# A change to a kernel

A Trainium2 kernel in Tile. Each change is traced through the code before it is run; then its result is given, and at the end why.

## The inputs

From the reference program:

~~~python
D_MODEL = 2048
BATCH = 1
SEQ = 512
DEPTH = 1
D_MIX = D_MODEL
GLA_HEADS = 4
GLA_DK = 64
GLA_DV = 128
GLA_GATE_RANK = 16
GLA_GATE_NORMALIZER = 16.0
HGRN_HEADS = 4
HGRN_DK = 128
HGRN_DV = 128
MLA_HEADS = 8
MLA_Q_RANK = 512
MLA_KV_RANK = 512
MLA_NOPE = 128
MLA_ROPE = 64
MLA_DV = 128
ROPE_THETA = 10000.0
D_FF = -(-8 * D_MODEL // (3 * 256)) * 256
CHUNK = 64
Q_BLOCK = 128
EPS = 1e-6
IN_SIZES = (
    GLA_HEADS * GLA_DK,
    GLA_HEADS * GLA_DK,
    GLA_HEADS * GLA_DV,
    GLA_GATE_RANK,
    GLA_HEADS * GLA_DV,
    HGRN_HEADS * HGRN_DK,
    HGRN_HEADS * HGRN_DK,
    HGRN_HEADS * HGRN_DV,
    HGRN_HEADS * HGRN_DV,
    MLA_Q_RANK,
    MLA_KV_RANK,
    MLA_ROPE,
)
D_IN = sum(IN_SIZES)
kernel_name = "hybrid_gla_hgrn2_mla_sandwich_trunk"
_first_inputs = setup_inputs
_narrow_inputs = setup_inputs
~~~

The reference program's inputs, by name, type and shape:

~~~text
x: float32 [1, 512, 2048]
positions: int32 [1, 512]
attn_pre_norm: float32 [1, 2048]
w_in: float32 [1, 2048, 4688]
gla_gate_w2: float32 [1, 16, 256]
gla_gate_b: float32 [1, 256]
gla_out_norm: float32 [1, 128]
hgrn_lb_logits: float32 [1, 512]
hgrn_out_norm: float32 [1, 128]
mla_q_norm: float32 [1, 512]
mla_wq_b: float32 [1, 512, 1536]
mla_kv_norm: float32 [1, 512]
mla_wkv_b: float32 [1, 512, 2048]
mla_out_norm: float32 [1, 1024]
w_out: float32 [1, 2048, 2048]
attn_post_norm: float32 [1, 2048]
ffn_pre_norm: float32 [1, 2048]
w_gate: float32 [1, 2048, 5632]
w_up: float32 [1, 2048, 5632]
w_down: float32 [1, 5632, 2048]
ffn_post_norm: float32 [1, 2048]
~~~

## The kernel

This version passes the check below. Parts that the changes do not touch are left out, as marked.

~~~python
from contextlib import ExitStack
import numpy as np
import concourse.bass as bass
import concourse.tile as tile
from concourse import mybir
F32 = mybir.dt.float32
F32R = mybir.dt.float32r
I32 = mybir.dt.int32
U8 = mybir.dt.uint8
AF = mybir.ActivationFunctionType
ALU = mybir.AluOpType
PSUM = bass.MemoryType.PSUM
P = 128
S = 512
D = 2048
KT = D // P
DFF = 5632
FT = DFF // P
EPS = 1e-6
NTT = S // P
NU = 62
NMIX = 15
NEXT = 22
NR = 3
NHU = 30
NEA = 8
NPRE = 24
NUNIT = FT
NLAST = 6
LOGEXP = "natural_log_exp_and_others"
NPOOL = 16
NWARM = 8
LEVELS = (64, 32, 16, 8, 4, 2, 1)
O_GQ, O_GK, O_GV, O_GLOW, O_GOUT = 0, 256, 512, 1024, 1040
O_HQ, O_HF, O_HI, O_HOUT = 1552, 2064, 2576, 3088
O_QC, O_KVC, O_KPE = 3600, 4112, 4624
C_PRE, C_POST, C_FFN = 0, 16, 32
C_MQ, C_MKV, C_MO = 48, 52, 56
C_GO, C_HO, C_LB, C_GB = 64, 65, 66, 70
C_INVF, C_SGN = 72, 73
NCC = 74
TWO_PI = 2.0 * np.pi
M23 = float(1.5 * 2 ** 23)
M34 = float(1.5 * 2 ** 34)
def _bits12(v):
    m, e = np.frexp(v)
    return float(np.ldexp(np.floor(m * 4096.0), e - 12))
# ... lines 48 to 50 left out
class Net:
    def __init__(self, tc, t, out):
        self.tc = tc
        self.nc = tc.nc
        self.t = t
        self.out = out
        self.uid = 0
    def nm(self, s):
        self.uid += 1
        return f"{s}{self.uid}"
    def u(self, dt=F32):
        return self.U.tile([P, 512], dt, tag="u", name=self.nm("u"))
    def mx(self, dt=F32):
        return self.M.tile([P, 512], dt, tag="m", name=self.nm("m"))
    def sm(self, n=4, dt=F32):
        return self.C.tile([P, 8], dt, tag="small", name=self.nm("sm"), bufs=20)[:, :n]
    def acc(self):
        return self.PA.tile([P, 512], F32, tag="acc", name=self.nm("acc"))
    def aux(self):
        return self.PX.tile([P, 512], F32, tag="aux", name=self.nm("aux"))
    def hp(self, off=40000):
        return self.tc.high_priority(off)
    def wload(self, src, n=1024):
        st = self.R.tile([P, 1024], F32, tag="ws", name=self.nm("ws"), bufs=NR)[:, :n]
        self.nc.sync.dma_start(st, src)
        return st
    def whi(self, st, n=1024):
        h = self.R.tile([P, 1024], F32R, tag="wh", name=self.nm("wh"), bufs=NR)[:, :n]
        self.nc.scalar.activation(h, st, AF.Copy)
        return h
    def wlo(self, st, h, n=1024, pool=0):
        nc = self.nc
        lo = self.R.tile([P, 1024], F32R, tag="wl", name=self.nm("wl"), bufs=NR)[:, :n]
        d = n - pool
        nc.vector.tensor_tensor(lo[:, :d], st[:, :d], h[:, :d], op=ALU.subtract)
        if pool:
            nc.gpsimd.tensor_tensor(lo[:, d:], st[:, d:], h[:, d:], op=ALU.subtract)
        return lo
    def wsplit(self, src, n=1024):
        with self.hp():
            st = self.wload(src, n)
            h = self.whi(st, n)
            return h, self.wlo(st, h, n)
    def mm3(self, ps, ah, al, bh, bl, start, stop):
        mm = self.nc.tensor.matmul
        mm(ps, lhsT=ah, rhs=bh, start=start, stop=False)
        mm(ps, lhsT=ah, rhs=bl, start=False, stop=False)
        mm(ps, lhsT=al, rhs=bh, start=False, stop=stop)
    def split(self, src, hi=None, lo=None, alloc=None):
        alloc = alloc or self.u
        hi = alloc(F32R) if hi is None else hi
        lo = alloc(F32R) if lo is None else lo
        self.nc.scalar.activation(hi, src, AF.Copy)
        self.nc.vector.tensor_tensor(lo, src, hi, op=ALU.subtract)
        return hi, lo
    def gemm_fm(self, w, blk, xs, evac, ps=None):
        nk = len(xs)
        ps = ps or [self.acc(), self.acc()]
# ... lines 109 to 116 left out
        with self.hp():
            for c in range(2):
                evac(c, ps[c])
    def gemm_tm(self, w, blk, xs, evac):
        nk = len(xs)
        ps = [self.acc() for _ in range(NTT)]
# ... lines 123 to 132 left out
        with self.hp():
            for tt in range(NTT):
                evac(tt, ps[tt])
    def rstd(self, ss, n, cols, eng=None):
        nc = self.nc
        eng = eng or nc.vector
        v = self.sm(cols)
        nc.vector.tensor_scalar(v, ss, 1.0 / n, EPS, op0=ALU.mult, op1=ALU.add)
        ii = self.sm(cols, I32)
        nc.vector.tensor_scalar(ii, v.bitcast(I32), 1, None, op0=ALU.logical_shift_right)
        y = self.sm(cols)
        nc.vector.tensor_scalar(y.bitcast(I32), ii, -1.0, 1597463007.0,
                                op0=ALU.mult, op1=ALU.add)
        w = self.sm(cols)
        eng.tensor_scalar(v, v, -0.5, None, op0=ALU.mult)
        for _ in range(3):
            eng.tensor_tensor(w, y, y, op=ALU.mult)
            eng.tensor_tensor(w, w, v, op=ALU.mult)
            if eng is nc.vector:
                eng.scalar_tensor_tensor(y, w, 1.5, y, op0=ALU.add, op1=ALU.mult)
            else:
                eng.tensor_scalar(w, w, 1.5, None, op0=ALU.add)
                eng.tensor_tensor(y, y, w, op=ALU.mult)
        return y
    def colsum(self, sqs, ps=None):
        ps = self.aux()[:, :NTT] if ps is None else ps
        for tt in range(NTT):
            for i, sq in enumerate(sqs):
                self.nc.tensor.matmul(ps[:, tt:tt + 1], lhsT=sq[:, tt * P:(tt + 1) * P],
                                      rhs=self.one, start=i == 0, stop=i == len(sqs) - 1)
        return ps
    def bcast(self, r):
        ps = self.aux()
        for tt in range(NTT):
            self.nc.tensor.matmul(ps[:, tt * P:(tt + 1) * P],
                                  lhsT=r[:, tt:tt + 1].broadcast_to([P, P]),
                                  rhs=self.ident, start=True, stop=True)
        return ps
    def colrms(self, sqs, n):
        return self.rstd(self.colsum(sqs), n, NTT)
    def run(self, ctx):
        tc, nc, t = self.tc, self.nc, self.t
        E = ctx.enter_context
        self.C = E(tc.tile_pool(name="cst", bufs=1))
        self.R = E(tc.tile_pool(name="ring", bufs=1))
        self.U = E(tc.tile_pool(name="uni", bufs=NU))
        self.PA = E(tc.tile_pool(name="pacc", bufs=4, space=PSUM))
        self.PX = E(tc.tile_pool(name="paux", bufs=4, space=PSUM))
        nc.scalar.preload_act_table_set(LOGEXP)
        self.consts()
        with tc.tile_pool(name="mix", bufs=NMIX) as self.M:
            c = lambda shape, dt, name: self.M.tile(shape, dt, name=name, bufs=1)
            self.rmask = c([P, 512], F32, "rmask")
            self.causal = c([P, 640], F32, "causal")
            self.w2 = c([P, 256], F32, "w2")
            self.rbx = c([P, 512], F32, "rbx")
            self.kph = c([P, 512], F32R, "kph")
            self.kpl = c([P, 512], F32R, "kpl")
            self.mixer()
        with tc.tile_pool(name="ec", bufs=1, reuse_waits="tile") as self.EC:
            self.wout()
        with tc.tile_pool(name="ext", bufs=NEXT, reuse_waits="tile") as self.M:
            self.down()
    def consts(self):
        nc, t = self.nc, self.t
        c = lambda shape, dt, name: self.C.tile(shape, dt, name=name)
        self.col = c([P, NCC], F32, "col")
        with self.hp():
            nc.sync.dma_start(self.col, t["cols"])
        self.ident = c([P, P], F32, "ident")
        self.one = c([P, 1], F32, "one")
        nc.gpsimd.memset(self.one, 1.0)
        self.lmask = c([P, 7 * 64], U8, "lmask")
    def g(self, i):
        return self.col[:, i:i + 1]
    def load_xk(self, k):
        nc, t = self.nc, self.t
        with self.hp():
            st = self.mx()
            nc.sync.dma_start(st, t["xT"][k])
            xh, xl = self.u(F32R), self.u(F32R)
            nc.scalar.activation(xh, st, AF.Copy, scale=self.g(C_PRE + k))
            nc.vector.scalar_tensor_tensor(xl, st, self.g(C_PRE + k), xh,
                                           op0=ALU.mult, op1=ALU.subtract)
            self.x.append((xh, xl))
        if k == 0:
            self.xss = st
            nc.scalar.activation(st, st, AF.Square)
        else:
            nc.scalar.activation(st, st, AF.Square)
            (nc.vector if k % 2 else nc.gpsimd).tensor_tensor(self.xss, self.xss, st, op=ALU.add)
    def wfirst(self, src):
        nc = self.nc
        r = [self.R.tile([P, 1024], dt, tag=tag, name=self.nm(tag), bufs=NR)
             for dt, tag in ((F32, "ws"), (F32R, "wh"), (F32R, "wl"))]
        for k in range(4):
            st, h, lo = (v[:, k * 256:(k + 1) * 256] for v in r)
            if k == 0:
                self.load_xk(0)
            with self.hp():
                nc.sync.dma_start(st, src[:, k * 256:(k + 1) * 256])
                nc.scalar.activation(h, st, AF.Copy)
                nc.vector.tensor_tensor(lo, st, h, op=ALU.subtract)
            if k:
                self.load_xk(k)
        return r[1], r[2]
    def first_blocks(self, w, evac):
# ... lines 240 to 246 left out
        ps = [[self.acc(), self.acc()] for _ in range(2)]
# ... lines 248 to 263 left out
        self.rx = self.C.tile([P, NTT], F32, name="rx")
# ... lines 265 to 278 left out
        wf, wt = t["wf"], t["wt"]
        def scaled(dst, fn=None, mul=None):
            def ev(c, ps):
                o = self.u()
                dst.append(o)
                if mul is None:
                    nc.vector.tensor_tensor(o, ps, self.rbx, op=ALU.mult)
                else:
                    nc.vector.scalar_tensor_tensor(o, ps, mul, self.rbx,
                                                   op0=ALU.mult, op1=ALU.mult)
                if fn is not None:
                    nc.scalar.activation(o, o, fn)
            return ev
        def tokmaj(dst, fn=AF.Copy):
            def ev(tt, ps):
                o = self.u()
                dst.append(o)
                nc.scalar.activation(o, ps, fn, scale=self.rx[:, tt:tt + 1])
            return ev
        hf, hq, hi, gk, gq, gv, qc, kvc = ([] for _ in range(8))
# ... lines 299 to 305 left out
        done = []
        def hgrn(h):
            k, b = self.hgrn_prep(h, hf[h])
            yield
            yield from self.gla_group(hq[h], k, b, 1.0, [(hi, h, 0, P, 4 + h)], done)
        def gla(p):
            b = self.gla_prep(p, kpe)
            yield
            yield from self.gla_group(gq[p], gk[p], b, 1.0 / 16.0,
                                      [(gv, 2 * p, 0, 64, 2 * p),
                                       (gv, 2 * p + 1, 64, 128, 2 * p + 1)], done)
        def weave(*gens):
            gens = list(gens)
            while gens:
                for g in list(gens):
                    if next(g, 0) == 0:
                        gens.remove(g)
# ... lines 323 to 350 left out
        def finish():
            for idx, o, r in done:
                sg = gates[2 + idx // 4]
                hs = slice(idx % 4 * P, (idx % 4 + 1) * P)
                for c in range(NTT):
                    cs = slice(c * P, (c + 1) * P)
                    nc.vector.scalar_tensor_tensor(o[:, cs], o[:, cs], r[:, c:c + 1],
                                                   sg[c][:, hs], op0=ALU.mult, op1=ALU.mult)
                y[idx] = o
# ... lines 360 to 366 left out
    def prep_lb(self):
        nc = self.nc
        lg = self.col[:, C_LB:C_LB + 4]
        c = lambda n: self.C.tile([P, 4], F32, name=n)
# ... lines 371 to 381 left out
        nc.vector.tensor_scalar(self.lbn, self.lba, -1.0, None, op0=ALU.mult)
    def softlog(self, src, bias=0.0):
        nc = self.nc
        l = self.mx()
        nc.scalar.activation(l, src, AF.Abs, bias=bias)
        nc.scalar.activation(l, l, AF.Exp, scale=-1.0)
        nc.scalar.activation(l, l, AF.Ln, bias=1.0)
        return l
    def scan(self, lg):
        b = self.mx()
        self.nc.vector.tensor_tensor_scan(b, self.rmask, lg, 0.0, op0=ALU.mult, op1=ALU.add)
        return b
    def hgrn_prep(self, h, x):
        nc = self.nc
        l = self.softlog(x)
        nc.vector.scalar_tensor_tensor(x, x, 0.0, l, op0=ALU.min, op1=ALU.subtract)
        nc.vector.tensor_scalar(x, x, self.lbc[:, h:h + 1], None, op0=ALU.add)
        l2 = self.softlog(x, self.lbn[:, h:h + 1])
        nc.vector.scalar_tensor_tensor(l, x, self.lba[:, h:h + 1], l2, op0=ALU.max, op1=ALU.add)
        b = self.scan(l)
        nc.scalar.activation(x, l, AF.Exp)
        nc.vector.tensor_scalar(x, x, -1.0, 1.0, op0=ALU.mult, op1=ALU.add)
        return x, b
    def low80(self):
        nc, t = self.nc, self.t
        ps = self.acc()
# ... lines 408 to 417 left out
    def gla_prep(self, p, low):
        nc = self.nc
        ps = self.aux()
        nc.tensor.matmul(ps, lhsT=self.w2[64:80, p * P:(p + 1) * P], rhs=low[64:80, :],
                         start=True, stop=True)
        z = self.mx()
        nc.scalar.activation(z, ps, AF.Identity, bias=self.g(C_GB + p))
        l = self.softlog(z)
        nc.vector.scalar_tensor_tensor(z, z, 0.0, l, op0=ALU.min, op1=ALU.subtract)
        return self.scan(z)
    def gla_group(self, q, k, b, esc, heads, done):
        nc = self.nc
        mm = nc.tensor.matmul
        nh = len(heads)
        A = []
# ... lines 433 to 445 left out
        for li, s in enumerate(LEVELS):
# ... lines 447 to 481 left out
            else:
                qt = self.M.tile([P, 256], F32, tag="qt", name=self.nm("qt"), bufs=4)
# ... lines 484 to 511 left out
        ps = self.aux()
# ... lines 513 to 516 left out
        ps = self.aux()
# ... lines 518 to 521 left out
        st = self.mx()
# ... lines 523 to 529 left out
        ss = self.sm(NTT * nh)
        for hi, (v, vh, p0, p1, idx) in enumerate(heads):
# ... lines 532 to 548 left out
        for hi, (idx, o) in enumerate(res):
            done.append((idx, o, rs[:, hi * NTT:(hi + 1) * NTT]))
    def rope_tables(self):
# ... lines 552 to 554 left out
        V = nc.vector
# ... lines 556 to 572 left out
    def rope(self, x, p1, y):
        nc = self.nc
        xs = self.mx()
        for b in range(0, p1, 64):
            nc.scalar.copy(xs[b:b + 32], x[b + 32:b + 64])
            nc.scalar.copy(xs[b + 32:b + 64], x[b:b + 32])
        nc.gpsimd.tensor_tensor(xs[:p1], xs[:p1], self.sinT[:p1], op=ALU.mult)
        nc.vector.tensor_tensor(y[:p1], x[:p1], self.cosT[:p1], op=ALU.mult)
        nc.vector.tensor_tensor(y[:p1], y[:p1], xs[:p1], op=ALU.add)
    def rope_k(self, low):
        nc = self.nc
        y = self.mx()
        self.rope(low, 64, y)
        nc.scalar.copy(y[64:128], y[0:64])
        self.split(y, self.kph, self.kpl)
# ... lines 588 to 597 left out
        ps = self.bcast(self.colrms(sqs[:1], 512))
        for i, x in enumerate(xs):
            nc.vector.scalar_tensor_tensor(x, x, self.g(c0 + i), ps, op0=ALU.mult, op1=ALU.mult)
    def mla(self, qn, kvn, y):
        nc, t = self.nc, self.t
        mm = nc.tensor.matmul
        scale = (128 + 64) ** -0.5
        ssum = self.u()
        hd = {}
# ... lines 607 to 610 left out
                def ev_v(tt, ps):
                    o = self.u()
                    nc.scalar.copy(o, ps)
                    v.append(o)
# ... lines 615 to 675 left out
        def transp(s, nk):
            pt = self.aux()
            for c in range(0, nk, P):
                nc.tensor.transpose(pt[:, c:c + P], s[:, c:c + P], self.ident)
            pT = self.mx()
            nc.scalar.copy(pT[:, :nk], pt[:, :nk])
            return pT
# ... lines 683 to 712 left out
        NUN = 8 * NTT
# ... lines 714 to 732 left out
        self.ssum = ssum
    def wout_chunk(self, y, b, kc, ps, ts=slice(0, S)):
        wh, wl = self.wsplit(self.t["wo"][b, kc])
        for k4 in range(4):
            k = kc * 4 + k4
            yh, yl = y[k]
            for c in range(2):
                sl = slice(k4 * 256 + c * P, k4 * 256 + (c + 1) * P)
                self.mm3(ps[c][:, ts], wh[:, sl], wl[:, sl], yh[:, ts], yl[:, ts],
                         k % 8 == 0, k % 8 == 7)
# ... lines 743 to 760 left out
    def wout(self):
        tc, nc = self.tc, self.nc
        p2 = self.wps2
        self.ms = []
        with ExitStack() as ea:
            self.M = ea.enter_context(tc.tile_pool(name="ea", bufs=NEA, reuse_waits="tile"))
            with self.hp():
                for b in range(2):
                    for c in range(2):
                        m, q = self.u(), self.mx()
                        nc.scalar.copy(m, self.wps[b][c])
                        nc.vector.tensor_copy(q, p2[b][c])
                        self.ms.append(m)
                        p2[b][c] = q
            with tc.manual_schedule(engines={mybir.EngineType.PE, mybir.EngineType.DVE,
                                             mybir.EngineType.Activation, mybir.EngineType.Pool}):
                self.bridge(p2, ea)
    def ev(self):
        return self.EC.tile([P, 256], F32, tag="ev", name=self.nm("ev"), bufs=5)
    def gv(self):
        return self.EC.tile([P, 512], F32, tag="g", name=self.nm("g"), bufs=4)
    def bridge(self, q01, ea):
        tc, nc, t, y = self.tc, self.nc, self.t, self.y
        H = (slice(0, 256), slice(256, 512))
        tt_ = nc.vector.tensor_tensor
        x2d, hd, pcd = t["x2d"], t["hd"], t["pcd"]
        ss = self.C.tile([P, 16], F32, name="ss2")
        mss = self.mx()
        ps, rs, sqs = {}, {}, {}
        pre_, post, cur = {}, {}, [0]
        hq = lambda: self.M.tile([P, 256], F32, tag="hq", name=self.nm("hq"), bufs=12)
        rm = [self.EC.tile([P, 256], F32, name=f"rm{i}") for i in range(2)]
        r2 = [self.EC.tile([P, 256], F32, name=f"r2{i}") for i in range(2)]
        def at(d, i, f, *args):
            d.setdefault(i, []).append((f, args))
        def ocolsum():
            rs["o"] = self.colsum([self.ssum])
        def orstd():
            rs["o"] = self.rstd(rs["o"], 1024, NTT)
        def obcast():
            rs["o"] = self.bcast(rs["o"])
        def ocopy():
            self.rbm = self.u()
            nc.scalar.copy(self.rbm, rs["o"])
        def ofix(k):
            m, q = self.ms[k], q01[k // 2][k % 2]
            nc.gpsimd.tensor_tensor(q, q, self.rbm, op=ALU.mult)
            nc.gpsimd.tensor_tensor(m, m, q, op=ALU.add)
            sq = mss if k == 0 else q
            nc.scalar.activation(sq, m, AF.Square)
            if k:
                nc.gpsimd.tensor_tensor(mss, mss, sq, op=ALU.add)
        def wout_mm(b, kc, hf):
            def f(wh, wl):
                if kc % 2 == 0:
                    al = self.aux if kc else self.acc
                    ps[b, hf, kc // 2] = al()[:, :256], al()[:, :256]
                p = ps[b, hf, kc // 2]
                for k4 in range(4):
                    k = kc * 4 + k4
                    yh, yl = y[k]
                    for c in range(2):
                        sl = slice(k4 * 256 + c * P, k4 * 256 + (c + 1) * P)
                        self.mm3(p[c], wh[:, sl], wl[:, sl], yh[:, H[hf]], yl[:, H[hf]],
                                 k % 8 == 0, k % 8 == 7)
            return f
        def evac(b, hf):
            if hf == 0:
                self.ms += [self.u(), self.u()]
            m = [self.ms[2 * b + c][:, H[hf]] for c in range(2)]
            for c in range(2):
                tt_(m[c], ps[b, hf, 1][c], self.rbm[:, H[hf]], op=ALU.mult)
            for c in range(2):
                tt_(m[c], m[c], ps[b, hf, 0][c], op=ALU.add)
            sqs[b, hf] = []
            for c in range(2):
                sq = hq()
                nc.scalar.activation(sq, self.ms[2 * b + c][:, H[hf]], AF.Square)
                if b < 7:
                    nc.gpsimd.tensor_tensor(mss[:, H[hf]], mss[:, H[hf]], sq, op=ALU.add)
                sqs[b, hf].append(sq)
        def colsum(hf):
            p = self.aux()
            for i in range(2):
                tt = 2 * hf + i
                ws = [mss[:, tt * P:(tt + 1) * P]]
                ws += [q[:, i * P:(i + 1) * P] for q in sqs[7, hf]]
                for j, wq in enumerate(ws):
                    nc.tensor.matmul(p[:, i:i + 1], lhsT=wq, rhs=self.one,
                                     start=j == 0, stop=j == len(ws) - 1)
            rs[hf] = p[:, :2]
        def rstd(hf):
            rs[hf] = self.rstd(rs[hf], D, 2)
        def bcast(hf):
            p = self.aux()
            for i in range(2):
                nc.tensor.matmul(p[:, i * P:(i + 1) * P],
                                 lhsT=rs[hf][:, i:i + 1].broadcast_to([P, P]),
                                 rhs=self.ident, start=True, stop=True)
            rs[hf] = p[:, :256]
        def rcopy(dst, hf):
            nc.scalar.copy(dst[hf], rs[hf])
        xr = {}
        def xload(hf, k):
            xr[k] = hq()
            nc.sync.dma_start(xr[k], t["xT"][k][:, H[hf]])
        def xk(hf, k):
            m, x = self.ms[k][:, H[hf]], xr.pop(k)
            nc.vector.scalar_tensor_tensor(m, m, self.g(C_POST + k), rm[hf],
                                           op0=ALU.mult, op1=ALU.mult)
            nc.gpsimd.tensor_tensor(m, x, m, op=ALU.add)
        trp = {}
        def tr(kq, tt):
            p = trp[kq, tt] = self.aux()
            for k4 in range(4):
                nc.tensor.transpose(p[:, k4 * P:(k4 + 1) * P],
                                    self.ms[kq * 4 + k4][:, tt * P:(tt + 1) * P], self.ident)
        def trout(kq, tt):
            p = trp.pop((kq, tt))
            o, q = self.mx(), self.mx()
            nc.scalar.copy(o, p)
            nc.sync.dma_start(x2d[tt, kq], o)
            nc.scalar.activation(q, o, AF.Square, accum_out=ss[:, 4 * tt + kq:4 * tt + kq + 1])
        def rstd2(hf):
            r = self.sm(2)
            nc.vector.reduce_sum(r, ss[:, 8 * hf:8 * hf + 8].rearrange("p (t k) -> p t k", t=2),
                                 axis=mybir.AxisListType.X)
            rs[hf] = self.rstd(r, D, 2)
        A = {n: [None] * 8 for n in ("A11", "A12", "A22", "S1", "S2", "S3", "S4")}
        def asplit(n, k, x):
            a = A[n][k] = self.u(F32R)
            nc.scalar.activation(a[:, :256], x, AF.Copy)
            at(pre_, cur[0] + 1, tt_, a[:, 256:], x, a[:, :256], ALU.subtract)
        def uk(hf, k):
            m = self.ms[k][:, H[hf]]
            nc.vector.scalar_tensor_tensor(m, m, self.g(C_FFN + k), r2[hf],
                                           op0=ALU.mult, op1=ALU.mult)
            if hf == 0:
                asplit(("A11", "A12")[k // 8], k % 8, m)
# ... lines 900 to 920 left out
        def tmp():
            return self.EB.tile([P, 1024], F32, tag="wt", name=self.nm("wt"), bufs=4)
        def tdiff(u, o, a, b):
            d = un[u]
            d[o] = tmp()
            tt_(d[o], d[a], d[b], op=ALU.subtract)
        def early(u, n):
            if n < 3:
                un[u][SRC[n]] = self.wload(wgu[u, n - 1])
            elif n == 6:
                tdiff(u, "t2", "22", "t1")
            elif n == 7:
                tdiff(u, "t3", "22", "12")
            elif n == 3:
                tdiff(u, "t4", "t2", "21")
        def raws(u):
# ... lines 937 to 939 left out
            for q in (2, 3):
                st = self.EB.tile([P, 1024], F32, tag="wsx", name=self.nm("wsx"), bufs=3)
# ... lines 942 to 948 left out
        SRC = {1: "11", 2: "21", 6: "t2", 7: "t3", 5: "t1", 3: "22", 4: "t4"}
        KIND = {1: "A11", 2: "A12", 3: "S4", 4: "A22", 5: "S1", 6: "S2", 7: "S3"}
        def prod(u, n, pre):
            def f(wh, wl):
                cnt[0] += 1
                p = (self.acc if pre or cnt[0] % 2 else self.aux)()[:, :256]
                for k in range(8):
                    a, c = A[KIND[n]][k], slice(k * P, (k + 1) * P)
                    self.mm3(p, wh[:, c], wl[:, c], a[:, :256], a[:, 256:], k == 0, k == 7)
                un[u][n] = p
            return f
# ... lines 960 to 989 left out
        def hout(u):
            d = un[u]
            tt_(d["v"], d["v"], d["g"], op=ALU.mult)
            nc.sync.dma_start(hd[u], d["v"])
            un[u] = None
        items = [(lambda b=b, kc=kc: self.wload(t["wo"][b, kc]), wout_mm(b, kc, hf), 256)
                 for hf in range(2) for b in range(2, 8) for kc in range(4)]
        NB = 24
# ... lines 998 to 1001 left out
        for k in range(4):
            at(pre_, 5 + 2 * k, ofix, k)
        for hf in range(2):
            o = hf * NB
            for b in range(2, 8):
                at(pre_, o + 4 * (b - 2) + 5, evac, b, hf)
            z = o + NB
            at(post, z + 1, colsum, hf)
            at(pre_, z + 3, rstd, hf)
            at(post, z + 4, bcast, hf)
            at(pre_, z + 6, rcopy, rm, hf)
            for k in range(KT):
                at(pre_, z + 4 + k // 2, xload, hf, k)
                at(pre_, z + 6 + k // 2, xk, hf, k)
            for kq in range(4):
                for tt in range(2):
                    at(post, z + 9 + 2 * kq, tr, kq, 2 * hf + tt)
                    at(pre_, z + 10 + 2 * kq, trout, kq, 2 * hf + tt)
            at(pre_, z + 17, rstd2, hf)
            at(post, z + 17 + hf, bcast, hf)
            at(pre_, z + 19 + hf, rcopy, r2, hf)
            if hf == 0:
                for k in range(KT):
                    at(pre_, z + 19 + k // 2, uk, hf, k)
            else:
                for k in range(8):
                    at(pre_, z + 20 + 3 * k, uk, hf, k)
                    at(pre_, z + 20 + 3 * k, uk, hf, k + 8)
                    at(pre_, z + 21 + 3 * k, spair, k, 0)
                    at(pre_, z + 22 + 3 * k, spair, k, 1)
        for u0 in range(0, NPRE, 4):
            for n in (1, 2):
                for u in range(u0, min(u0 + 4, NPRE)):
                    i = len(items)
                    items.append((lambda u=u, n=n: self.wload(wgu[u, n - 1]), prod(u, n, True), 256))
                    at(pre_, i + 1, pevac, u, n, True)
        npre = len(items)
        tops = {}
        for u in (*range(NPRE, NUNIT), *range(NPRE)):
            for n in ((6, 7, 5, 3, 4) if u < NPRE else (1, 2, 6, 7, 5, 3, 4)):
                i = len(items)
                if n == 6:
                    at(tops, i - 2, raws, u)
                    at(tops, i - 1, tdiff, u, "t1", "12", "11")
                at(tops, i, early, u, n)
                items.append((lambda u=u, n=n: un[u][SRC[n]], prod(u, n, False), 0))
                at(pre_, i + 1, pevac, u, n, False)
            at(pre_, i + 2, hout, u)
        srcs, his, los = [], [], []
        nt = 0
        for i in range(len(items) + 2):
            cur[0] = i
            n = min(i + 3, len(items))
            while len(srcs) < n:
                srcs.append(items[len(srcs)][0]())
            while len(his) < n:
                his.append(self.whi(srcs[len(his)]))
            for f, args in sorted(pre_.get(i, ()), key=lambda v: v[0] is not rcopy):
                f(*args)
            if i + 5 == npre:
                nt = npre - 2
                ea.close()
                self.EB = ea.enter_context(tc.tile_pool(name="eb", bufs=1, reuse_waits="tile"))
            while nt and nt <= i + 3:
                for f, args in tops.get(nt, ()):
                    f(*args)
                nt += 1
            while len(los) < n:
                j = len(los)
                los.append(self.wlo(srcs[j], his[j], 1024, items[j][2] if j > NPOOL else 0))
            if i < len(items):
                items[i][1](his[i], los[i])
                his[i] = los[i] = srcs[i] = None
            for f, args in post.get(i, ()):
                f(*args)
    def down(self):
        nc, t = self.nc, self.t
        hs = []
        def load(k):
            h = self.u() if k < NHU else self.mx()
            nc.sync.dma_start(h, t["hd"][k])
            hs.append(h)
        for k in range(4):
            load(k)
        gr, x2 = [], {}
        def loads():
            for i in range(4):
                gr.append(self.u())
                nc.scalar.dma_start(gr[i], t["grow"][:, i * 512:(i + 1) * 512].broadcast_to([P, 512]))
            for tt in range(NTT):
                for c in range(4):
                    x2[tt, c] = self.u()
                    nc.scalar.dma_start(x2[tt, c], t["x2d"][tt, c])
        fg, ssc = {}, {}
        def evac(p, tt, ps):
            if p == 0:
                ssc[tt] = self.C.tile([P, 4], F32, name=f"ssc{tt}")
            for c in range(2):
                cc = p * 2 + c
                f = self.u()
                nc.scalar.activation(f, ps[c], AF.Square, accum_out=ssc[tt][:, cc:cc + 1])
                nc.vector.tensor_tensor(f, ps[c], gr[cc], op=ALU.mult)
                fg[tt, cc] = f
        for p in range(2):
            ps = {tt: (self.acc(), self.aux()) for tt in range(NTT)}
            nlast = NLAST if p else 0
            for k in range(FT - nlast):
                wh, wl = self.wsplit(t["wd"][p, k])
                if p == 0 and k + 4 < FT:
                    load(k + 4)
                with self.hp():
                    hh, hl = self.split(hs[k], alloc=self.mx if p or k > 16 else self.u)
                if p == 0 and k == 24:
                    loads()
                for tt in range(NTT):
                    ts = slice(tt * P, (tt + 1) * P)
                    for c in range(2):
                        cs = slice(c * 512, (c + 1) * 512)
                        self.mm3(ps[tt][c], hh[:, ts], hl[:, ts], wh[:, cs], wl[:, cs],
                                 k == 0, k == FT - 1)
            if not p:
                for tt in range(NTT):
                    evac(p, tt, ps[tt])
                continue
            last = []
            for k in range(FT - nlast, FT):
                with self.hp():
                    st = self.wload(t["wd"][p, k])
                    last.append((self.split(hs[k], alloc=self.mx), [self.split(st[:, :512]),
                                                     self.split(st[:, 512:])]))
            for tt in range(NTT):
                ts = slice(tt * P, (tt + 1) * P)
                for i, ((hh, hl), w) in enumerate(last):
                    for c in range(2):
                        self.mm3(ps[tt][c], hh[:, ts], hl[:, ts], *w[c], False, i == nlast - 1)
                evac(p, tt, ps[tt])
                ss = self.sm(1)
                nc.vector.reduce_sum(ss, ssc[tt], axis=mybir.AxisListType.X)
                r = self.rstd(ss, D, 1)
                for cc in range(4):
                    nc.vector.scalar_tensor_tensor(fg[tt, cc], fg[tt, cc], r, x2[tt, cc],
                                                   op0=ALU.mult, op1=ALU.add)
                    nc.sync.dma_start(self.out[tt * P:(tt + 1) * P, cc * 512:(cc + 1) * 512],
                                      fg[tt, cc])
def _fm(w, cols=None):
    if cols is not None:
        w = w[:, cols]
    k, n = w.shape
    return np.ascontiguousarray(
        w.reshape(k // 512, 4, P, n // 256, 256).transpose(3, 0, 2, 1, 4)
    ).reshape(n // 256, k // 512, P, 1024)
def _tm(w, cols):
    w = w[:, cols]
    k, n = w.shape
    return np.ascontiguousarray(
        w.reshape(k // 256, 2, P, n // 512, 512).transpose(3, 0, 2, 1, 4)
    ).reshape(n // 512, k // 256, P, 1024)
def _r(a, n):
    return np.arange(a, a + n)
def _layout(i):
    f = {k: np.asarray(v) for k, v in i.items()}
    a = {}
    a["xT"] = np.ascontiguousarray(
        f["x"][0].T).reshape(KT, P, S)
    w = f["w_in"][0]
    a["wf"] = _fm(w, np.concatenate([
        _r(O_HF, 512), _r(O_HQ, 512), _r(O_GK, 256), _r(O_GQ, 256),
        _r(O_QC, 512), _r(O_KVC, 512)]))
    a["wt"] = _tm(w, np.concatenate([_r(O_HI, 512), _r(O_GV, 512), _r(O_GOUT, 512),
                                     _r(O_HOUT, 512)]))
    a["w80"] = np.ascontiguousarray(
        w[:, np.concatenate([_r(O_KPE, 64), _r(O_GLOW, 16)])]
        .reshape(2, 8, P, 80).transpose(0, 2, 1, 3)).reshape(2, P, 640)
    q = f["mla_wq_b"][0]
    kv = f["mla_wkv_b"][0]
    a["wqr"] = np.ascontiguousarray(
        q[:, np.concatenate([_r(192 * h + 128, 64) for h in range(8)])]
        .reshape(4, P, 4, P).transpose(2, 1, 0, 3)).reshape(4, P, 512)
    a["wqk"] = _fm(np.concatenate(
        [m[:, c] for h in range(8) for m, c in ((q, _r(192 * h, 128)), (kv, _r(256 * h, 128)))],
        axis=1))
    a["wkvv"] = _tm(kv, np.concatenate([_r(256 * h + 128, 128) for h in range(8)]))
    a["wo"] = _fm(f["w_out"][0])
    a["wgu"] = np.ascontiguousarray(np.stack([f["w_gate"][0], f["w_up"][0]])
                                    .reshape(2, 2, 8, P, FT, P).transpose(4, 0, 1, 3, 2, 5)
                                    ).reshape(FT, 4, P, 1024)
    a["wd"] = np.ascontiguousarray(
        f["w_down"][0].reshape(FT, P, 2, 1024).transpose(2, 0, 1, 3))
    a["w2"] = np.ascontiguousarray(f["gla_gate_w2"][0])
    a["pos"] = np.ascontiguousarray(f["positions"].reshape(1, S))
    a["grow"] = np.ascontiguousarray(f["ffn_post_norm"].reshape(1, D))
    T = lambda n: f[n][0].reshape(-1, P).T
    invf = np.float32(10000.0) ** (-np.arange(0, 64, 2, dtype=np.float32) / np.float32(64.0))
    sgn = np.where(np.arange(P) % 64 < 32, -1.0, 1.0).astype(np.float32)
    a["cols"] = np.ascontiguousarray(np.concatenate([
        T("attn_pre_norm"), T("attn_post_norm"), T("ffn_pre_norm"), T("mla_q_norm"),
        T("mla_kv_norm"), T("mla_out_norm"), T("gla_out_norm"), T("hgrn_out_norm"),
        T("hgrn_lb_logits"), T("gla_gate_b"), np.tile(invf, 4)[:, None], sgn[:, None]], axis=1))
# ... lines 1200 to 1202 left out
    a["lmask"] = np.concatenate(
        [((j // (2 * s) == ii // s) & (j % (2 * s) < s)).astype(np.int32) for s in LEVELS], axis=1)
    a["rmask"] = np.ascontiguousarray(np.broadcast_to(
        (np.arange(S) % P != 0).astype(np.float32), (P, S)))
    a["causal"] = np.where(np.arange(640)[None, :] - 384 <= j, 0.0, -1e30).astype(np.float32)
    return a
def kernel(**inputs):
    import concourse.bacc as bacc
    from concourse.bass_utils import run_bass_kernel_spmd
    arrays = _layout(inputs)
    nc = bacc.Bacc("TRN2", target_bir_lowering=False, num_devices=1)
    t = {n: nc.dram_tensor(n + "_in", v.shape, mybir.dt.from_np(v.dtype),
                           kind="ExternalInput").ap() for n, v in arrays.items()}
    for n, shape in (("x2d", (4, 4, P, 512)), ("hd", (FT, P, 512)), ("pcd", (NPRE, 2, P, 256))):
        t[n] = nc.dram_tensor(n, shape, F32, kind="Internal").ap()
    out = nc.dram_tensor("out_y", (S, D), F32, kind="ExternalOutput").ap()
    with tile.TileContext(nc, schedule_with_timeline_sim=True) as tc, ExitStack() as ctx:
        Net(tc, t, out).run(ctx)
    r = run_bass_kernel_spmd(nc, [{n + "_in": v for n, v in arrays.items()}], core_ids=[0])
    return r.results[0]["out_y"].reshape(1, S, D)
~~~

## The check

Each version is built for the chip and then run in the instruction-level simulator with its race detector on. The run must end, and the outputs must be finite and agree with the reference within bounds. A version can fail by a data race, a semaphore race, a deadlock, NaN or inf, wrong values, a read of memory that it has not written, or a refusal by the build. The simulator fills memory that was never written with NaN and refuses most reads of bytes that still belong to an earlier tile. Tile gives a tile its slot at its first write; tiles of one tag take their slots in the order in which the code first writes them, while other ready work may be reordered; a deadlock over slots is found when the kernel is built.

## Change 1, to the kernel above

~~~diff
--- before.py
+++ after.py
@@ -20,13 +20,10 @@
 NTT = S // P
 NU = 62
 NMIX = 15
-NEXT = 22
 NR = 3
-NHU = 30
 NEA = 8
 NPRE = 24
 NUNIT = FT
-NLAST = 6
 LOGEXP = "natural_log_exp_and_others"
 NPOOL = 16
 NWARM = 8
@@ -191,8 +188,6 @@
             self.mixer()
         with tc.tile_pool(name="ec", bufs=1, reuse_waits="tile") as self.EC:
             self.wout()
-        with tc.tile_pool(name="ext", bufs=NEXT, reuse_waits="tile") as self.M:
-            self.down()
     def consts(self):
         nc, t = self.nc, self.t
         c = lambda shape, dt, name: self.C.tile(shape, dt, name=name)
@@ -1047,6 +1042,7 @@
                 items.append((lambda u=u, n=n: un[u][SRC[n]], prod(u, n, False), 0))
                 at(pre_, i + 1, pevac, u, n, False)
             at(pre_, i + 2, hout, u)
+        self.down_items(items, pre_, post, tops, at)
         srcs, his, los = [], [], []
         nt = 0
         for i in range(len(items) + 2):
@@ -1074,75 +1070,194 @@
                 his[i] = los[i] = srcs[i] = None
             for f, args in post.get(i, ()):
                 f(*args)
-    def down(self):
+    def down_items(self, items, pre_, post, tops, at):
         nc, t = self.nc, self.t
-        hs = []
-        def load(k):
-            h = self.u() if k < NHU else self.mx()
-            nc.sync.dma_start(h, t["hd"][k])
-            hs.append(h)
-        for k in range(4):
-            load(k)
-        gr, x2 = [], {}
-        def loads():
+        base = len(items)
+        duos = [NPRE + 4 * d for d in range((FT - NPRE) // 4)] + [4 * d for d in range(NPRE // 4)]
+        chunks = [duos[i:i + 2] for i in range(0, len(duos), 2)]
+        nchunk = len(chunks)
+        S, raw, W = {}, {}, {}
+        acc = {}
+        bank = {}
+        gr, x2, ssc = {}, {}, {}
+        D, G = nc.vector, nc.gpsimd
+        def sload(d):
+            r = raw[d] = {}
+            for n, e, hs in (("11", 0, 0), ("21", 0, 256), ("22", 1, 256), ("12", 1, 0)):
+                r[n] = self.u()
+                nc.sync.dma_start(
+                    r[n].rearrange("p (k s) -> p k s", k=2),
+                    t["hd"][d + e:d + 4:2].rearrange("k p s -> p k s")[:, :, hs:hs + 256])
+        def ssum13(d):
+            r = raw[d]
+            r["S1"] = self.u()
+            G.tensor_tensor(r["S1"], r["21"], r["22"], op=ALU.add)
+            G.tensor_tensor(r["21"], r["11"], r["21"], op=ALU.subtract)
+            r["S3"] = r.pop("21")
+        def ssum2(d):
+            r = raw[d]
+            G.tensor_tensor(r["11"], r["S1"], r["11"], op=ALU.subtract)
+            r["S2"] = r.pop("11")
+        def ssum4(d):
+            r = raw[d]
+            G.tensor_tensor(r["S2"], r["12"], r["S2"], op=ALU.subtract)
+            r["S4"] = r.pop("S2")
+        KEY = {"A11": "11", "A12": "12", "A22": "22", "S1": "S1", "S2": "S2", "S3": "S3",
+               "S4": "S4"}
+        def conv(d, kind):
+            src = raw[d][KEY[kind]]
+            S[d, kind] = self.split(src)
+        ORDER = (1, 5, 6, 3, 7, 4, 2)
+        KIND = {1: "A11", 2: "A12", 3: "S4", 4: "A22", 5: "S1", 6: "S2", 7: "S3"}
+        SRC = {1: "11", 2: "21", 3: "22", 4: "t4", 5: "t1", 6: "t2", 7: "t3"}
+        ROW = {"11": (0, 0), "12": (0, 1), "21": (1, 0), "22": (1, 1)}
+        TAG = {"11": "wt", "21": "wt", "12": "wsx", "22": "ws"}
+        def wtile(tag):
+            if tag == "ws":
+                return self.R.tile([P, 1024], F32, tag="ws", name=self.nm("ws"), bufs=NR)
+            return self.EB.tile([P, 1024], F32, tag=tag, name=self.nm(tag),
+                                bufs={"wt": 4, "wsx": 3}[tag])
+        def load(c, p, d, q):
+            st = W[c, p, d, q] = wtile(TAG[q])
+            nc.sync.dma_start(st, t["wd"][p, duos.index(d), ROW[q][0] * 2 + ROW[q][1]])
+        def tsum(c, p, d, n):
+            w = lambda q: W[c, p, d, q]
+            if n == 5:
+                o = w("11") if len(chunks[c]) > 1 else wtile("wt")
+                D.tensor_tensor(o, w("12"), w("11"), op=ALU.subtract)
+                W[c, p, d, "t1"] = o
+            elif n == 6:
+                o = w("11")
+                D.tensor_tensor(o, w("22"), w("t1"), op=ALU.subtract)
+                W[c, p, d, "t2"] = o
+            elif n == 7:
+                G.tensor_tensor(w("12"), w("22"), w("12"), op=ALU.subtract)
+                W[c, p, d, "t3"] = w("12")
+            else:
+                D.tensor_tensor(w("t2"), w("21"), w("t2"), op=ALU.subtract)
+                W[c, p, d, "t4"] = w("t2")
+        def prod(c, p, n, d):
+            def f(wh, wl):
+                if (c, p, n) == (0, 0, 1) and d == chunks[0][0]:
+                    bank["X"] = [self.acc(), self.acc()]
+                    bank["Z"] = [self.acc(), self.acc()]
+                if c == 0 and n == 2 and d == chunks[0][0]:
+                    bank[p] = [self.aux(), self.aux()]
+                ps = bank["X" if n in (1, 6, 7) else p if n == 2 else "Z"]
+                hi, lo = S[d, KIND[n]]
+                first = d == chunks[c][0] and (n in (1, 5, 4) or (n == 2 and c == 0))
+                last = d == chunks[c][-1]
+                for tt in range(2):
+                    for j in range(2):
+                        a = slice(j * 256 + tt * P, j * 256 + (tt + 1) * P)
+                        w = slice(j * 512, (j + 1) * 512)
+                        mm = lambda l, r, st, sp: nc.tensor.matmul(
+                            ps[tt], lhsT=l[:, a], rhs=r[:, w], start=st, stop=sp,
+                            skip_group_check=True)
+                        mm(hi, wh, first and j == 0, False)
+                        mm(hi, wl, False, False)
+                        mm(lo, wh, False, last and j == 1)
+            return f
+        EV = {1: ("C11",), 5: ("C22",), 6: ("C12",), 3: ("C12",), 7: ("C22", "C21"), 4: ("C21",)}
+        def evac(c, p, n):
+            ps = bank["X" if n in (1, 6, 7) else "Z"]
+            for name in EV[n]:
+                for tt in range(2):
+                    a = acc.get((p, name, tt))
+                    if a is None:
+                        a = acc[p, name, tt] = self.u()
+                        nc.scalar.copy(a, ps[tt])
+                    elif p and n != 7:
+                        g = self.gv()
+                        nc.scalar.copy(g, ps[tt])
+                        G.tensor_tensor(a, a, g, op=ALU.add)
+                    else:
+                        D.tensor_tensor(a, ps[tt], a, op=ALU.add)
+        def tail_loads():
             for i in range(4):
-                gr.append(self.u())
-                nc.scalar.dma_start(gr[i], t["grow"][:, i * 512:(i + 1) * 512].broadcast_to([P, 512]))
-            for tt in range(NTT):
-                for c in range(4):
-                    x2[tt, c] = self.u()
-                    nc.scalar.dma_start(x2[tt, c], t["x2d"][tt, c])
-        fg, ssc = {}, {}
-        def evac(p, tt, ps):
-            if p == 0:
-                ssc[tt] = self.C.tile([P, 4], F32, name=f"ssc{tt}")
-            for c in range(2):
-                cc = p * 2 + c
-                f = self.u()
-                nc.scalar.activation(f, ps[c], AF.Square, accum_out=ssc[tt][:, cc:cc + 1])
-                nc.vector.tensor_tensor(f, ps[c], gr[cc], op=ALU.mult)
-                fg[tt, cc] = f
-        for p in range(2):
-            ps = {tt: (self.acc(), self.aux()) for tt in range(NTT)}
-            nlast = NLAST if p else 0
-            for k in range(FT - nlast):
-                wh, wl = self.wsplit(t["wd"][p, k])
-                if p == 0 and k + 4 < FT:
-                    load(k + 4)
-                with self.hp():
-                    hh, hl = self.split(hs[k], alloc=self.mx if p or k > 16 else self.u)
-                if p == 0 and k == 24:
-                    loads()
-                for tt in range(NTT):
-                    ts = slice(tt * P, (tt + 1) * P)
-                    for c in range(2):
-                        cs = slice(c * 512, (c + 1) * 512)
-                        self.mm3(ps[tt][c], hh[:, ts], hl[:, ts], wh[:, cs], wl[:, cs],
-                                 k == 0, k == FT - 1)
-            if not p:
-                for tt in range(NTT):
-                    evac(p, tt, ps[tt])
-                continue
-            last = []
-            for k in range(FT - nlast, FT):
-                with self.hp():
-                    st = self.wload(t["wd"][p, k])
-                    last.append((self.split(hs[k], alloc=self.mx), [self.split(st[:, :512]),
-                                                     self.split(st[:, 512:])]))
-            for tt in range(NTT):
-                ts = slice(tt * P, (tt + 1) * P)
-                for i, ((hh, hl), w) in enumerate(last):
-                    for c in range(2):
-                        self.mm3(ps[tt][c], hh[:, ts], hl[:, ts], *w[c], False, i == nlast - 1)
-                evac(p, tt, ps[tt])
-                ss = self.sm(1)
-                nc.vector.reduce_sum(ss, ssc[tt], axis=mybir.AxisListType.X)
-                r = self.rstd(ss, D, 1)
+                gr[i] = self.u()
+                nc.sync.dma_start(gr[i], t["grow"][:, i * 512:(i + 1) * 512].broadcast_to([P, 512]))
+            for tt in (2, 3, 0, 1):
                 for cc in range(4):
-                    nc.vector.scalar_tensor_tensor(fg[tt, cc], fg[tt, cc], r, x2[tt, cc],
-                                                   op0=ALU.mult, op1=ALU.add)
-                    nc.sync.dma_start(self.out[tt * P:(tt + 1) * P, cc * 512:(cc + 1) * 512],
-                                      fg[tt, cc])
+                    x2[tt, cc] = self.u()
+                    nc.sync.dma_start(x2[tt, cc], t["x2d"][tt, cc])
+        def stat(p, name, tt, eng=None):
+            f = acc[p, name, tt]
+            row, col = int(name[1]) - 1, int(name[2]) - 1
+            tok, cc = 2 * row + tt, 2 * col + p
+            if tok not in ssc:
+                ssc[tok] = self.C.tile([P, 4], F32, name=f"ssc{tok}")
+            if name == "C11":
+                D.tensor_tensor(f, bank[p][tt], f, op=ALU.add)
+            sq = self.gv()
+            nc.scalar.activation(sq, f, AF.Square, accum_out=ssc[tok][:, cc:cc + 1])
+            (eng or G).tensor_tensor(f, f, gr[cc], op=ALU.mult)
+        def final(tok):
+            ss = self.sm(1)
+            D.reduce_sum(ss, ssc[tok], axis=mybir.AxisListType.X)
+            r = self.rstd(ss, D_, 1)
+            row, tt = tok // 2, tok % 2
+            for cc in range(4):
+                f = acc[cc % 2, f"C{row + 1}{cc // 2 + 1}", tt]
+                D.scalar_tensor_tensor(f, f, r, x2[tok, cc], op0=ALU.mult, op1=ALU.add)
+                nc.sync.dma_start(self.out[tok * P:(tok + 1) * P, cc * 512:(cc + 1) * 512], f)
+        D_ = 2048
+        for d in chunks[0]:
+            at(pre_, base - 16, sload, d)
+        steps = {"A11": -10, "S1": -7, "S2": -4, "S4": 0, "S3": 2, "A22": 5, "A12": 8}
+        for k, d in enumerate(chunks[0]):
+            at(pre_, base - 13 + k, ssum13, d)
+            at(pre_, base - 8 + k, ssum2, d)
+            at(pre_, base - 2 + k, ssum4, d)
+            for kind, o in steps.items():
+                at(pre_, base + o + k, conv, d, kind)
+        for c, ds in enumerate(chunks):
+            nd = len(ds)
+            for p in range(2):
+                b0 = len(items)
+                lead = {"11": -6, "12": -5, "22": -4, "21": 1}
+                if b0 == base:
+                    lead = {"11": -4, "12": -3, "22": -2, "21": 1}
+                for q, o in lead.items():
+                    for k, d in enumerate(ds):
+                        at(pre_, b0 + o + k, load, c, p, d, q)
+                for o, n in enumerate(ORDER):
+                    for k, d in enumerate(ds):
+                        i = len(items)
+                        if n in (5, 6, 4):
+                            at(tops, i, tsum, c, p, d, n)
+                        elif n == 7:
+                            at(tops, i - 2, tsum, c, p, d, n)
+                        items.append((lambda c=c, p=p, d=d, n=n: W[c, p, d, SRC[n]],
+                                      prod(c, p, n, d), 0))
+                    if n in EV:
+                        at(pre_, len(items), evac, c, p, n)
+                if c + 1 < nchunk:
+                    nx = chunks[c + 1]
+                    for k, d in enumerate(nx):
+                        if p == 0:
+                            at(pre_, b0 + 2 + k, sload, d)
+                            at(pre_, b0 + 8 + 2 * k, ssum13, d)
+                        else:
+                            at(pre_, b0 + 2 + k, ssum2, d)
+                            at(pre_, b0 + 6 + k, ssum4, d)
+                            for o, n in enumerate(ORDER):
+                                at(pre_, b0 + 2 * o + k, conv, d, KIND[n])
+        end = len(items)
+        at(pre_, end - 15, tail_loads)
+        done = {0: ("C12", "C22", "C21", "C11")}
+        for k, name in enumerate(done[0]):
+            for tt in range(2):
+                at(pre_, end - 6 + k, stat, 0, name, tt)
+        for name, o in (("C12", -2), ("C22", -1), ("C21", 0)):
+            for tt in range(2):
+                at(pre_, end + o, stat, 1, name, tt)
+        for tok in (2, 3):
+            at(pre_, end, final, tok)
+        for tt in range(2):
+            at(pre_, end + 1, stat, 1, "C11", tt, D)
+        for tok in (0, 1):
+            at(pre_, end + 1, final, tok)
 def _fm(w, cols=None):
     if cols is not None:
         w = w[:, cols]
@@ -1185,8 +1300,10 @@
     a["wgu"] = np.ascontiguousarray(np.stack([f["w_gate"][0], f["w_up"][0]])
                                     .reshape(2, 2, 8, P, FT, P).transpose(4, 0, 1, 3, 2, 5)
                                     ).reshape(FT, 4, P, 1024)
+    order = [NPRE + 4 * d for d in range((FT - NPRE) // 4)] + [4 * d for d in range(NPRE // 4)]
     a["wd"] = np.ascontiguousarray(
-        f["w_down"][0].reshape(FT, P, 2, 1024).transpose(2, 0, 1, 3))
+        f["w_down"][0].reshape(FT // 4, 2, 2, P, 2, 2, 512)[[k // 4 for k in order]]
+        .transpose(5, 0, 2, 4, 3, 1, 6)).reshape(2, FT // 4, 4, P, 1024)
     a["w2"] = np.ascontiguousarray(f["gla_gate_w2"][0])
     a["pos"] = np.ascontiguousarray(f["positions"].reshape(1, S))
     a["grow"] = np.ascontiguousarray(f["ffn_post_norm"].reshape(1, D))
~~~

### Trace

1. Hunks in order.
- Constants: `NEXT`, `NHU`, `NLAST` go.
- `run`: pool `ext` and `down()` go.
- `bridge`: `down_items` appends to `items`, `pre_`, `tops` inside the manual schedule.
- `down_items`: seven-product form of the down projection. It uses tags `u` (62), `wt` (4), `wsx` (3), `ws` (3), `g` (4), four `acc` and four `aux` banks; reads `hd`, `wd`, `grow`, `x2d`; writes `out`.
- `_layout`: `wd` becomes (2, 11, 4, 128, 1024).

2. Indices. `duos` = 24,28,32,36,40,0,4,8,12,16,20; chunks (24,28),(32,36),(40,0),(4,8),(12,16),(20). `end` = base+5·28+14. `hd[d+e:d+4:2]` gives units d+e and d+e+2. The `wd` reshape reads [duo, j, e, P, col, p, 512], so its row block is 4·duo+2j+e, which matches, and the transpose gives [p, duo, e·2+col, P, j·512]. The column is col·1024+p·512, the same as `cc = 2 * col + p`. `order` equals `duos`.

3. Do the sums give the product? S1=A21+A22, S3=A11−A21, S2=S1−A11, S4=A12−S2; t1=B12−B11, t2=B22−t1, t3=B22−B12, t4=B21−t2, the negated T4.
- X: M1 goes to C11, M1+M6 to C12, M1+M6+M7 to C22 and C21.
- Z: M5 goes to C22, M5+M3 to C12, then a restart for A22·t4 to C21.
- `bank[p]` collects M2 over all chunks and joins C11 in `stat`.
These are the four Winograd blocks, with the sign of M4 carried by t4.

4. PSUM flags. Each `ps[tt]` is [128,512] fp32, one bank. `first and j == 0` starts X at n=1, Z at n=5 and n=4, and `bank[p]` only at c=0. n=6, 7 and 3 add on bits that stay set: the Trainium skill, "PSUM — Partial Sum Buffer", states that `last_mm` leaves the bits alone and that a synchronised read inside a group is allowed. With b0 the first item of a two-duo pass, evacs fall at b0+2 (X), +4 (Z), +6 (X), +8 (Z), +10 (X), +12 (Z), each before that bank's next write at +4, +6, +8, +10, +14, +16. At c=0, n=7, `D.tensor_tensor` and `nc.scalar.copy` both read X, one tile whose bank Tile orders between engines. GpSimd adds only `a` and `g`, both SBUF, and each DVE add has one PSUM input.

5. PSUM slots. X and Z hold all four `acc`, `bank[0]` and `bank[1]` all four `aux`. `stat`, `final` and `rstd` allocate none. The last `pevac` runs at base; Z is first written at base+2, `bank[0]` at base+12. `pevac` and `raws` are partly left out.

6. Loop timing. Item j is fetched, `whi`'d and `wlo`'d in trip j−2; `tops[j]` runs in trip j−3, ahead of that trip's `wlo`. Is a weight overwritten before its split is complete? Two duos, k=0,1:
- "11" is split in trip b0−2+k; t1 overwrites it in b0−1+k.
- t1 is split in b0+k; t2 overwrites it in b0+1+k.
- t2 is split in b0+2+k; t4 follows in b0+7+k, after "21" loads at b0+1+k.
- t3 overwrites "12" in b0+3+k, after t1 read it.
For the single duo, t1 is formed in b0−2, before the `wlo` of "11" in that trip. `w("11") if len(chunks[c]) > 1 else wtile("wt")` gives it a fresh tile. t2 lands on "11" in b0−1, is split in b0, and t4 comes in b0+2, after the load at b0+1. Every load (−6, −5, −4, or −4, −3, −2 at base) precedes its first reader.

7. `wt` slots. The "11" tile lives until t4's `wlo` in trip b0+8+k; "21" lives from b0+1+k to b0+10+k. The next "11" load sits in `pre_` of b0+8+k with all four slots held. Is that a cycle? The slot is freed by the `wlo` later in the same trip, which reads `srcs` and `his` already made and needs only the `wl` slot of item i−1. No DVE instruction ahead of it reads the waiting load, whose first reader is in trip b0+12+k. The DMA stalls and proceeds. In the last chunk at b0+1 the live tiles are "11", "21" and the next "11", three of four. At the join, unit 23's t1, t2 and t3 are finished by trip base−5, before the loads at base−4 and base−3.

8. `wsx` and `ws`. "12" lives b0−5+k to b0+6+k, with the next load at b0+9+k. "22" lives b0−4+k to b0+4+k, with the next load at b0+10+k. Two of three slots at most.

9. Activation order. First chunk: A11 split at −10+k, `ssum2` overwrites "11" at −8+k, S2 split at −4+k, `ssum4` at −2+k, S4 split at 0+k, S3 at 2+k, A22 at 5+k, A12 at 8+k; their items are at base+6, +8, +10, +12. Later chunks: A11 at b0+k, `ssum2` at b0+2+k, S2 at b0+4+k. `ssum4` and the S4 `conv` share b0+6+k, with `ssum4` registered first, so the key "S4" exists and holds the final value.

10. `u` slots. A11 and A12 are last used by unit 43, leaving 40 A tiles. At base−6: 8 raw, 2 S1, 8 split tiles, less one freed S1, so 57 of 62 from the printed lines. The 8 S2 tiles free after item base−5. Steady state: 16 `acc`, 28 splits, 10 raw, plus 2 while a `conv` precedes the item that frees two, 56. At `tail_loads` (end−15): 16+14+2+20 = 52. All fit.

11. DRAM reads. `hout(u)` writes `hd[u]` in the order 24..43, 0..23, the last at base+1. `sload` of 24..31 is at base−16; units 0..3 are read at base+31; units 20..23 at base+114. `trout` wrote `x2d` far earlier. Each read follows its writer in the trace.

12. Tail. p=0 ends with item end−8, and its `stat` calls begin at end−6. For p=1 the evacs are n=3 at end−3, n=7 at end−2, n=4 at end−1; `stat` takes C12 at end−2, C22 at end−1, C21 at end. `final(2)` and `final(3)` then find columns 0..3 of `ssc` written. C11 and tokens 0, 1 run at end+1, which `range(len(items) + 2)` reaches. `gr` and `x2` were loaded at end−15.

13. Space and names. No tag grows, and `ext` is removed. `split` allocates from `self.u`, not from the closed `self.M`. `D_` is bound before `final` runs. The removed block held no explicit wait. On `skip_group_check` and the stepped slice of `hd`, the Trainium skill does not say; the slice keeps 1 KiB contiguous runs and partitions in dim 0.

14. Weighing. No fault follows from the printed lines. The possible ones, in order met: a build refusal of the new keyword or slice, then a slot deadlock if the left-out lines hold more `u` tiles. The riskiest new access is the in-place overwrite of "11" by t1, closed for the single duo by `else wtile("wt")` and for pairs by the one-trip gap in step 6. The version is expected to pass.

Verdict before the run: it passes the check (chance of passing: 72 in 100).

### Result

The version passed the check.

## Why change 1 passed

A near version read memory that it had not written, or went out of bounds:

~~~text
RuntimeError: Attempt to read data for psum tensor acc3176_18709 (id: 615) accessed memory that's potentially conflicting with
  - acc3144_18534 (line 65, 
~~~

From that version to this one:

~~~diff
--- before.py
+++ after.py
@@ -1139,5 +1139,5 @@
         def prod(c, p, n, d):
             def f(wh, wl):
-                if (c, p, n) == (0, 0, 1):
+                if (c, p, n) == (0, 0, 1) and d == chunks[0][0]:
                     bank["X"] = [self.acc(), self.acc()]
                     bank["Z"] = [self.acc(), self.acc()]
~~~

The near version broke at the one-time allocation of `bank["X"]` and `bank["Z"]` in `prod`. Pool `pacc` has `bufs=4`, and X and Z take all four `acc` slots to the end of the kernel. `chunks[0]` holds two duos, 24 and 28, so `(c, p, n) == (0, 0, 1)` is true for two items. The clause `and d == chunks[0][0]` limits the allocation to duo 24, the item where `first` is true and the matmul has `start` set; duo 28 then adds into the same tiles.

Without the clause, duo 28 allocates X again. Its `first` is false, so its opening matmul accumulates without `start` into a new tile whose bytes belong to an earlier `acc` tile. The message names two `acc` tiles, `acc3176_18709` and `acc3144_18534`; likely the second X tile and the slot's earlier owner. `evac` would also miss duo 24's M1, left in the abandoned tiles.

The refusal is the checker's rule on reading an earlier tile's bytes. The Trainium skill, "PSUM — Partial Sum Buffer", states that a group opening without `first_mm` adds onto stale data where the bit is set; on a chip that means wrong sums (not run). The simulator pass settles nothing about the chip.

The trace in hindsight. Steps 3, 4 and 6 decided it: the seven products, the start flags against the evac trips, and the in-place weight sums against their splits. Step 5 counted four `acc` tiles but never tested `d == chunks[0][0]`, the clause that keeps them allocated once, and step 14 ranked the t1 overwrite as riskier. Steps 5, 7 and 10 rested partly on left-out lines (`pevac`, `raws`, `spair`). The result settles step 14's doubts: the build accepts `skip_group_check` and the stepped `hd` slice, and the 62 `u` slots suffice.

To carry over. Where PSUM tiles are allocated inside a per-item closure and accumulate over several items, count how many items meet the allocation condition, and check that the allocating item is the one whose first matmul has `start` set.
